# A change to a kernel

A Trainium2 kernel in raw Bass. Each change is traced through the code before it is run; then its result is given, and at the end why.

## The inputs

From the reference program:

~~~python
D_MODEL = 1024
BATCH = 1
SEQ = 512
DEPTH = 1
PLE_DIM = 256
EPS = 1e-6
GM_WIDTH = 512
GM_GROUPS = 8
GM_CHUNK = 128
HG_HEADS = 4
HG_KEY = 128
HG_VAL = 128
HG_CHUNK = 64
HG_KW = HG_HEADS * HG_KEY
HG_VW = HG_HEADS * HG_VAL
IN_SPLITS = [GM_WIDTH, GM_WIDTH, HG_KW, HG_KW, HG_VW, HG_VW, D_MODEL, D_MODEL]
IN_COLS = sum(IN_SPLITS)
N_GROUPS = 4
EXP_PER_GROUP = 8
N_EXPERTS = N_GROUPS * EXP_PER_GROUP
TOP_K = 2
D_EXPERT = 512
MOE_BLOCK = 128
CHUNK = 64
Q_BLOCK = 128
SB_HEADS = 8
SB_HEAD_DIM = 64
SB_WIDTH = SB_HEADS * SB_HEAD_DIM
GLA_HEADS = 4
GLA_KEY_WIDTH = D_MODEL // 2
GLA_VALUE_WIDTH = D_MODEL
GLA_DK = GLA_KEY_WIDTH // GLA_HEADS
GLA_DV = GLA_VALUE_WIDTH // GLA_HEADS
GLA_GATE_RANK = 16
GLA_GATE_TAU = 16.0
D_FF = 4 * D_MODEL
SPLIT_SIZES = (SB_WIDTH, SB_WIDTH, SB_WIDTH,
               GLA_KEY_WIDTH, GLA_KEY_WIDTH, GLA_VALUE_WIDTH, GLA_VALUE_WIDTH, GLA_GATE_RANK,
               D_MODEL, D_MODEL)
_drawn_inputs = setup_inputs
def setup_inputs(seed=0):
    out = dict(first_inputs(seed))
    for name, value in second_inputs(seed + 1).items():
        if name != "x":
            out[name + "_2"] = value
    return out
def setup_inputs(seed=0):
    import zlib
    import numpy as np
    out = dict(_drawn_inputs(seed))
    spreads = {}
    factors = {'gm_ln_g': 8.0,
     'gm_ln_b': 27.722,
     'hg_lb_param': 4.399,
     'g_ple': 5.382,
     'norm_mix_2': 3.531,
     'b_gate_up_2': 3.983,
     'gla_norm_2': 21.502,
     'norm_mlp_2': 10.646,
     'norm_final_2': 8.046}
    for name, (base, spread) in spreads.items():
        noise = np.random.default_rng([zlib.crc32(name.encode()), seed]).standard_normal(out[name].shape)
        drawn = base * np.exp(spread * noise) if base else spread * noise
        out[name] = __import__('jax').numpy.asarray(drawn.astype(out[name].dtype))
    for name, factor in factors.items():
        out[name] = (out[name] * factor).astype(out[name].dtype)
    return out
~~~

## The kernel

This version passes the check below. Parts that the changes do not touch are left out, as marked.

~~~python
from contextlib import ExitStack
import concourse.bass as bass
from concourse import mybir
ALU = mybir.AluOpType
ACT = mybir.ActivationFunctionType
F32 = mybir.dt.float32
F32R = mybir.dt.float32r
I32 = mybir.dt.int32
U32 = mybir.dt.uint32
AX = mybir.AxisListType
ds = bass.ds
P = 128
EPS = 1e-6
HUGE = 3.0e38
class Gemm:
    def __init__(self, after, units, chunks, taker, ktiles=4):
        self.taker, self.other_taker = taker, bool(after) and after.taker != taker
        self.units, self.chunks, self.ktiles = units, chunks, ktiles
        self.chunk0 = after.chunk1 if after else 0
        self.tile0 = after.tile1 if after else 0
        self.chunk1 = self.chunk0 + units * chunks
        self.tile1 = self.tile0 + 4 * units
class Chain:
    def __init__(self, eng, sem):
        self.eng, self.sem, self.n = eng, sem, 0
        self.turn, self.per = None, 0
    def did(self, ins):
        ins.then_inc(self.sem, 1)
        self.n += 1
    def settle(self):
        self.eng.wait_ge(self.sem, self.n if self.turn is None else self.turn * self.per + self.n)
# ... lines 32 to 37 left out
def two_blocks(nc, A, out):
    T, D = A["x"].shape[1:]
    NT, KT = T // P, D // P
    GW = A["gm_ln_g"].shape[1]
    GG = A["gm_w_sp"].shape[1]
    GD = GW // GG
    HW = A["hg_norm_g"].shape[1]
    NH = HW // P
# ... lines 46 to 50 left out
    PD = A["p"].shape[3]
    SBH, SBD = 8, 64
    GR = A["w_gate_up_2"].shape[1]
    DV = A["gla_norm_2"].shape[1]
# ... lines 55 to 61 left out
    g_vi = Gemm(None, 2, 2, "act")
# ... lines 63 to 65 left out
    g_upa = Gemm(g_gb, 2, 1, "dve")
    g_upb = Gemm(g_upa, 2, 1, "dve")
    g_out = Gemm(g_upb, 2, 2, "dve")
    g_pg = Gemm(g_out, 2, 2, "act")
    g_ple = Gemm(g_pg, 2, 1, "dve", ktiles=PD // P)
# ... lines 71 to 75 left out
    g_pgla = Gemm(g_psb, 2, 2, "dve")
    g_out2 = Gemm(g_pgla, 2, 2, "dve")
    HALVES = 2
    FH = FF // HALVES
    g_ff = []
# ... lines 81 to 89 left out
    with ctx:
# ... lines 91 to 95 left out
        def sem(name):
            return ctx.enter_context(nc.semaphore(name))
# ... lines 98 to 111 left out
        eps_col = small("eps_col", [P, 1])
        one_col = small("one_col", [P, 1])
        lb_par = small("lb_par", [P, 2, NH])
# ... lines 115 to 117 left out
        hg_gain = small("hg_gain", [P, NH])
        gate_bias = small("gate_bias", [P, NH])
        gla_gain = small("gla_gain", [P, DV // P])
        ssq = small("ssq", [P, NT])
        rstd = small("rstd", [P, NT])
# ... lines 123 to 126 left out
        b_sp = small("b_sp", [GG, P])
# ... lines 128 to 134 left out
        act_hi = at("act_hi", 13, [P, KT, T], F32R)
        act_lo = at("act_lo", 21, [P, KT, T], F32R)
# ... lines 137 to 139 left out
        xn = at("xn", 45, [P, NT, D])
# ... lines 141 to 148 left out
        ga_fm = at("ga_fm", F + 24, [P, KT, T])
# ... lines 150 to 152 left out
        w_sp = at("w_sp", F + 40, [P, GG, P])
        w_spT = at("w_spT", F + 42, [P, GG, P])
        ln_g = at("ln_g", F + 44, [P, GW])
        ln_b = at("ln_b", F + 45, [P, GW])
# ... lines 157 to 164 left out
        rs_hg = at("rs_hg", F + 40, [P, T])
        head_sel = at("head_sel", F + 41, [P, NH, P])
# ... lines 167 to 213 left out
        p_tm = at("p_tm", F + 24, [P, NT, PD])
        pT_hi = at("pT_hi", F + 26, [P, PD // P, T], F32R)
# ... lines 216 to 255 left out
        bank = [ctx.enter_context(nc.psum_tensor(f"bank{b}", [P, 512], F32)) for b in range(8)]
        gb, mb = bank[:4], bank[4:]
        x_in = [sem(f"x_in{t}") for t in range(NT)]
        w_loaded = [sem(f"w_loaded{s}") for s in range(2)]
# ... lines 260 to 266 stand in the diff
        dve_own, act_own, pool_own = sem("dve_own"), sem("act_own"), sem("pool_own")
        lb_diff, lb_sig = sem("lb_diff"), sem("lb_sig")
# ... lines 269 to 277 left out
        hg_ss, hg_sd, hg_rs, hg_rsb, yb_done = (sem("hg_ss"), sem("hg_sd"), sem("hg_rs"),
                                                sem("hg_rsb"), sem("yb_done"))
        y_hi, y_lo = sem("y_hi"), sem("y_lo")
        AT_MERGED = 2 * NH
        AT_YO = AT_MERGED + KT
        AT_YG = AT_YO + NH
        AT_MIX = AT_YG + KT
        merged = sem("merged")
# ... lines 286 to 289 left out
        r_shift, r_pool = sem("r_shift"), sem("r_pool")
# ... lines 291 to 300 left out
        p_in, p_turned, p_hi, p_lo = sem("p_in"), sem("p_turned"), sem("p_hi"), sem("p_lo")
        x_ple = sem("x_ple")
# ... lines 303 to 321 left out
        ROWS_ONLY = (3, 6)
        def turned_before(n):
            return 2 * NT * (n - sum(m < n for m in ROWS_ONLY))
        def all_out(g):
            return g.tile1 + 4
# ... lines 327 to 333 left out
        def _(sp):
# ... lines 335 to 375 left out
            sp.wait_ge(w_lo_done, g_out.chunk1)
            sp.wait_ge(route_pad, 1)
# ... lines 378 to 382 left out
            def load_piece(j, e0, free):
                q = j % 2
                if free is not None:
                    sp.wait_ge(moe_pe, free)
# ... lines 387 to 394 left out
                sp.dma_start(ring[j][:, :, :], src).then_inc(ring_in[j // 2], 16)
            sp.wait_ge(y_lo, AT_MERGED + KT)
            for j in range(12):
                load_piece(j, 0, None)
            for t in range(NT):
                sp.wait_ge(n_xn, NT + t + 1)
                sp.dma_start(h2_dram[t * P:(t + 1) * P, :], xn[:, t, :]).then_inc(h2_stored, 16)
# ... lines 402 to 406 left out
            sp.wait_ge(routed, 1)
            fullest = sp.value_load(most[0:1, 0:1], min_val=0, max_val=T)
            with sp.Fori(1, ROUNDS) as r:
                with sp.If(fullest > r * SLOTS):
                    with sp.Fori(0, PAIRS) as i:
                        for j in range(12):
                            load_piece(j, i * 2, i * 9 + r * (9 * PAIRS) + (9 + PIECE_USED[j]))
                    for s in range(2):
                        sp.wait_ge(y_stored[s], r * (16 * PAIRS // 2) + 16 * PAIRS // 2)
                    sp.sem_inc(round_done, 1)
            for t in range(NT):
                for c in range(2):
                    sp.dma_start(y_in[2 * t + c][:, :], y_dram[c * T + t * P:c * T + (t + 1) * P, :])\
                        .then_inc(y_back[t], 16)
            sp.dma_start(p_tm[:, :, :], A["p"][0, 0].rearrange("(t p) d -> p t d", p=P)).then_inc(p_in, 16)
            load_units(g_pg, A["w_pg"][0], 0)
            load_units(g_ple, A["w_ple"][0], 0)
            load_gain(3, A["g_final"])
            load_gain(4, A["norm_mix_2"][0])
            w_in2 = A["w_in_2"][0]
# ... lines 427 to 430 left out
            sp.wait_ge(low_pad, 1)
            sp.dma_start(low_f[:, :, 0:GR], w_in2[:, 9 * 512:9 * 512 + GR]
                         .rearrange("(k p) n -> p k n", p=P)).then_inc(low_in, 16)
            sp.dma_start(gate_up[:, :], A["w_gate_up_2"][0]).then_inc(low_in, 16)
# ... lines 435 to 446 left out
            for t in range(NT):
                sp.wait_ge(n_xn, 6 * NT + t + 1)
                sp.dma_start(out_dram[t], xn[:, t, :]).then_inc(out_stored, 16)
            sp.wait_ge(out_stored, 16 * NT)
        @block.gpsimd
        def _(pool):
            own = Chain(pool, pool_own)
            pool.dma_start(lb_par[:, :, :], A["hg_lb_param"].rearrange("l (h p) -> p l h", p=P),
                           allow_slow_non_contiguous=True).then_inc(params_in, 16)
            pool.dma_start(hg_gain[:, :], A["hg_norm_g"][0].rearrange("(h p) -> p h", p=P),
                           allow_slow_non_contiguous=True).then_inc(params_in, 16)
            pool.dma_start(gate_bias[:, :], A["b_gate_up_2"][0].rearrange("(h p) -> p h", p=P),
                           allow_slow_non_contiguous=True).then_inc(params_in, 16)
            pool.dma_start(gla_gain[:, :], A["gla_norm_2"][0].rearrange("(h p) -> p h", p=P),
                           allow_slow_non_contiguous=True).then_inc(params_in, 16)
            pool.dma_start(w_sp[:, :, :], A["gm_w_sp"][0].rearrange("g t s -> t g s")).then_inc(params_in, 16)
            pool.dma_start(b_sp[:, :], A["gm_b_sp"][0]).then_inc(params_in, 16)
            for t, name in ((ln_g, "gm_ln_g"), (ln_b, "gm_ln_b")):
                pool.dma_start(t[:, :], A[name].broadcast_to([P, GW])).then_inc(params_in, 16)
            own.did(pool.memset(ident[:, :], 0.0))
            own.did(pool.memset(earlier[:, :], 1.0))
            own.did(pool.memset(group_sel[:, :], 1.0))
            own.did(pool.iota(level_mask[:, 0, :], pattern=[[0, P]], base=0, channel_multiplier=1))
            own.did(pool.iota(level_mask[:, 1, :], pattern=[[1, P]], base=0, channel_multiplier=0))
            own.settle()
            pool.affine_select(out=ident[:, :], in_=ident[:, :], compare_op=ALU.not_equal, fill=1.0,
                               base=0, pattern=[[-1, P]], channel_multiplier=1).then_inc(const_pool, 1)
            pool.affine_select(out=earlier[:, :], in_=earlier[:, :], compare_op=ALU.is_gt, fill=0.0,
                               base=0, pattern=[[1, P]], channel_multiplier=-1).then_inc(const_pool, 1)
            pool.memset(ones[:, :], 1.0).then_inc(const_pool, 1)
            pool.memset(eps_col[:, :], EPS).then_inc(const_pool, 1)
            pool.memset(one_col[:, :], 1.0).then_inc(const_pool, 1)
            own.did(pool.affine_select(out=group_sel[:, :], in_=group_sel[:, :], compare_op=ALU.is_ge,
                                       fill=0.0, base=0, pattern=[[1, GW]], channel_multiplier=-GD))
            own.settle()
            pool.affine_select(out=group_sel[:, :], in_=group_sel[:, :], compare_op=ALU.is_ge, fill=0.0,
                               base=GD - 1, pattern=[[-1, GW]], channel_multiplier=GD)\
                .then_inc(const_pool, 1)
            pool.wait_ge(const_dve, 1)
            pool.affine_select(out=level_mask[:, 2, :], in_=level_mask[:, 2, :], compare_op=ALU.is_gt,
                               fill=0.0, base=0, pattern=[[1, P]], channel_multiplier=-1)\
                .then_inc(const_pool, 1)
            pool.wait_ge(params_in, 16 * 8)
            pool.affine_select(out=w_sp[:, :, :], in_=w_sp[:, :, :], compare_op=ALU.is_ge, fill=0.0,
# ... lines 491 to 506 left out
            pool.sem_inc(r_pool, 1)
            pool.wait_ge(w_lo_done, g_out.chunk1)
            pool.memset(route_f[:, :, :], 0.0).then_inc(route_pad, 1)
            pool.wait_ge(pe_tiles, 4 * g_out.chunk1)
# ... lines 511 to 517 left out
            pool.sem_inc(r_pool, 1)
# ... lines 519 to 617 left out
            pool.sem_inc(r_pool, 1)
        @block.scalar
        def _(act):
            own = Chain(act, act_own)
            def split_hi(c, s, ktiles=4):
                act.wait_ge(w_loaded[s], (c // 2 + 1) * 16 if isinstance(c, int) else c * 8 + (16 - 8 * s))
                if not isinstance(c, int) or c >= 2:
                    act.wait_ge(pe_tiles, (c - 1) * 4)
                act.activation(w_hi[s][:, 0:ktiles, :], w_stage[s][:, 0:ktiles, :], ACT.Copy)\
                    .then_inc(w_hi_done, 1)
            def evac_unit(last_chunk, put):
                for j in range(4):
                    act.wait_ge(pe_tiles, last_chunk * 4 + j + 1)
                    put(j).then_inc(evacuated, 1)
            def evac_f(dst, func, scale=1.0):
                return lambda j: act.activation(dst[:, j, :], gb[j][:, :], func, scale=scale)
# ... lines 634 to 653 stand in the diff
            split_hi(c + 1, 1)
            act.wait_ge(lb_diff, 1)
            act.activation(lb[:, :], lb_neg[:, :], ACT.Sigmoid).then_inc(lb_sig, 1)
            split_hi(c + 2, 0)
            evac_unit(c + 1, evac_f(v_tm, ACT.Gelu_apprx_tanh))
            split_hi(c + 3, 1)
            act.wait_ge(ln_var, 1)
            act.activation(ln_rstd[:, :], ln_mv[:, :, 1], ACT.Sqrt, bias=eps_col[:, 0:1]).then_inc(ln_sd, 1)
# ... lines 662 to 670 left out
            for b in range(2):
                act.wait_ge(wsp_turned, b + 1)
                act.activation(w_spT[:, 4 * b:4 * b + 4, :],
                               mb[b][:, :].rearrange("p (g t) -> p g t", g=4), ACT.Copy).then_inc(wspT_done, 1)
# ... lines 675 to 679 left out
            for h in range(NH):
                act.activation(b_fm[:, h, :], f_fm[:, h, :], ACT.Ln, bias=lb[:, h:h + 1],
                               scale=lb_not[:, h:h + 1]).then_inc(hg_log, 1)
# ... lines 683 to 687 left out
            act.activation(b_fm[:, :, :], kend_fm[:, :, :], ACT.Exp, scale=-1.0).then_inc(hg_exp, 1)
            for t in range(NT):
# ... lines 690 to 692 left out
                act.activation(attT[0:HC, t, :, 0:HC], diag[0:HC, :, 0:HC], ACT.Copy).then_inc(hg_att_out, 1)
                act.activation(attT[HC:P, t, :, HC:P], diag[HC:P, :, HC:P], ACT.Copy).then_inc(hg_att_out, 1)
                act.wait_ge(hg_att, 2 * t + 2)
                low = mb[2 * (t % 2) + 1][:, :].rearrange("p (h t) -> p h t", h=NH)
                act.activation(attT[0:HC, t, :, HC:P], low[0:HC, :, HC:P], ACT.Copy).then_inc(hg_att_out, 1)
            for t in range(NT):
                act.wait_ge(kend_turned, t + 1)
                act.activation(kend_tm[:, t, :], mb[t][:, :], ACT.Copy).then_inc(kend_done, 1)
# ... lines 701 to 707 left out
            for h in range(NH):
                act.wait_ge(hg_o, h + 1)
                act.activation(o_fm[:, h, :], mb[h][:, :], ACT.Copy).then_inc(hg_o_out, 1)
                act.activation(sq_fm[:, h, :], mb[h][:, :], ACT.Square).then_inc(hg_sq, 1)
            evac_unit(g_gb.chunk1 - 1, lambda j: act.activation(gb_fm[:, 4 + j, :], gb[j][:, :], ACT.Sigmoid))
            act.wait_ge(ya_done, NH)
            for h in range(NH):
                act.activation(act_hi[:, h, :], u_fm[:, h, :], ACT.Copy).then_inc(y_hi, 1)
            act.wait_ge(hg_ss, 1)
            act.activation(rs_hg[:, :], mb[0][:, :], ACT.Sqrt, bias=eps_col[:, 0:1], scale=1.0 / P)\
# ... lines 718 to 737 stand in the diff
            act.activation(logitT[:, :], mb[0][:, :], ACT.Copy).then_inc(lgT_out, 1)
            act.wait_ge(r_shift, 1)
# ... lines 740 to 760 left out
            main_round_done(act)
            fullest = act.value_load(most[0:1, 0:1], min_val=0, max_val=T)
            with act.Fori(1, ROUNDS) as r:
                with act.If(fullest > r * SLOTS):
                    experts_act(r)
            norm(2, lambda t: act.wait_ge(x_moe, t + 1))
            split_hi(g_pg.chunk0, 0)
            split_hi(g_pg.chunk0 + 1, 1)
            act.wait_ge(p_turned, 2)
            for b in range(2):
                act.activation(pT_hi[:, b, :], mb[b][:, :], ACT.Copy).then_inc(p_hi, 1)
            split_hi(g_pg.chunk0 + 2, 0)
            evac_unit(g_pg.chunk0 + 1, lambda j: act.activation(sg_tm[:, j, 0:512], gb[j][:, :], ACT.Sigmoid))
            split_hi(g_pg.chunk0 + 3, 1)
# ... lines 775 to 781 stand in the diff
            units = ([(g_qk, 0, evac_f(sbq, ACT.Copy)), (g_qk, 1, evac_f(sbk, ACT.Copy)),
                      (g_vv, 0, evac_f(sbv, ACT.Copy)),
                      (g_vv, 1, lambda j: act.activation(gv_tm[:, j, 0:512], gb[j][:, :], ACT.Copy)),
                      (g_vv, 2, lambda j: act.activation(gv_tm[:, j, 512:D], gb[j][:, :], ACT.Copy))])
# ... lines 786 to 808 left out
            act.activation(low_hi[:, :, :], low_f[:, :, :], ACT.Copy).then_inc(low_split, 1)
            act.wait_ge(low_z, 1)
            act.activation(lowT[:, :], mb[0][0:GR, :], ACT.Copy).then_inc(lowT_done, 1)
            for h in range(NH):
# ... lines 813 to 817 left out
                act.activation(la_sum[:, h, :], la_sum[:, h, :], ACT.Ln, bias=one_col[:, 0:1]).then_inc(la_act, 1)
# ... lines 819 to 836 left out
            for t in range(NT):
                act.wait_ge(gkend_turned, t + 1)
                act.activation(gkend_tm[:, t, :], mb[t][:, :], ACT.Copy).then_inc(gkend_done, 1)
            for n in range(KT):
                h, o = n // 2, (go_a if n < 4 else go_b)
                act.wait_ge(gl_o, n + 1)
                act.activation(o[:, n % 4, :], mb[n % 2][:, :], ACT.Copy).then_inc(gl_o_out, 1)
                if n >= 4:
                    act.wait_ge(gl_ss, h - 1)
                act.activation(gsq[h % 2][:, n % 2, :], mb[n % 2][:, :], ACT.Square).then_inc(gl_sq, 1)
# ... lines 847 to 849 left out
            for u in range(4):
                dst = gs_fm if u < 2 else gg_fm
# ... lines 852 to 858 left out
            for h in range(4):
                act.activation(act_hi[:, h, :], sbq[:, h, :], ACT.Copy).then_inc(y_hi, 1)
            split_hi(g_psb.chunk0, 0)
            split_hi(g_psb.chunk0 + 1, 1)
            act.wait_ge(pe_tiles, 4 * g_psb.chunk1)
            for k in range(KT):
                o = go_a if k < 4 else go_b
                act.wait_ge(yg_done, k + 1)
                act.activation(act_hi[:, k, :], o[:, k % 4, :], ACT.Copy).then_inc(y_hi, 1)
# ... lines 868 to 870 left out
            split_hi(g_out2.chunk0, 0)
            split_hi(g_out2.chunk0 + 1, 1)
            act.wait_ge(pe_tiles, 4 * g_pgla.chunk1)
            for k in range(KT):
                act.wait_ge(mixed, k + 1)
# ... lines 876 to 882 stand in the diff
                    seen = u * 4 + (j + 1) + (4 * up.units * h - 4)
                    if not (h == 0 and isinstance(u, int) and u == 0):
                        act.wait_ge(hid_sq, seen)
                    act.activation(relu_t[j][:, :], gb[j][:, :], ACT.Relu).then_inc(evacuated, 1)
                for j in range(4):
                    act.wait_ge(evacuated, (u * 4) + up.tile0 + 4 + j + 1)
                    if h:
                        act.wait_ge(pe_tiles, 4 * g_ff[h - 1][1].chunk1)
                    act.activation(at_tile(hid_hi, u, j), relu_t[j][:, :], ACT.Square).then_inc(hid_hi_done, 1)
            for h, (up, down) in enumerate(g_ff):
# ... lines 893 to 902 left out
                relu_unit(h, up.units - 1, up.chunk1 - 1)
                split_hi(down.chunk0 + 1, 1)
# ... lines 905 to 911 stand in the diff
            def split_lo(c, s, ktiles=4):
                dve.wait_ge(w_hi_done, c + 1)
                dve.tensor_tensor(w_lo[s][:, 0:ktiles, :], w_stage[s][:, 0:ktiles, :],
                                  w_hi[s][:, 0:ktiles, :].bitcast(F32), ALU.subtract).then_inc(w_lo_done, 1)
            def split_los(g):
                n = g.units * g.chunks // 2
                if n == 1:
                    for s in range(2):
                        split_lo(g.chunk0 + s, s, g.ktiles)
                    return
                with dve.Fori(0, n) as i:
                    for s in range(2):
# ... lines 924 to 948 stand in the diff
                    put(j)
            dve.wait_ge(const_pool, 5)
# ... lines 951 to 954 left out
            dve.wait_ge(const_pool, 7)
# ... lines 956 to 963 left out
            dve.wait_ge(params_in, 16 * 8)
            dve.tensor_tensor(lb_neg[:, :], lb_par[:, 0, :], lb_par[:, 1, :], ALU.subtract).then_inc(lb_diff, 1)
            dve.wait_ge(lb_sig, 1)
            own.did(dve.tensor_scalar(lb_neg[:, :], lb[:, :], -1.0, None, ALU.add))
            dve.tensor_scalar(lb_not[:, :], lb[:, :], -1.0, 1.0, ALU.mult, ALU.add).then_inc(const_dve, 1)
            split_lo(2, 0)
            for t in range(NT):
                dve.wait_ge(evacuated, 4 + t + 1)
# ... lines 972 to 982 left out
            for t in range(NT):
# ... lines 984 to 988 left out
                dve.tensor_tensor(v_tm[:, t, :], v_tm[:, t, :], ln_b[:, :], ALU.add).then_inc(v_normed, 1)
# ... lines 990 to 1034 left out
            for t in range(NT - 1):
                for h in range(NH):
# ... lines 1037 to 1040 left out
                    else:
                        dve.wait_ge(hg_state, NH * (t - 1) + h + 1)
                        dve.scalar_tensor_tensor(s_hg[:, t, h, :], s_hg[:, t - 1, h, :], ln_stats[:, t, h:h + 1],
                                                 ds_h, ALU.mult, ALU.add).then_inc(hg_state, 1)
# ... lines 1045 to 1066 stand in the diff
                def both(j, u=u):
                    gate_tile(gb_fm, 4 * u + j, j)
                    dve.wait_ge(evacuated, g_upb.tile0 + 4 + 4 * u + j + 1)
                    dve.tensor_tensor(ga_fm[:, 4 * u + j, :], ga_fm[:, 4 * u + j, :], gb_fm[:, 4 * u + j, :],
# ... lines 1071 to 1079 stand in the diff
            split_lo(g_out.chunk0 + 2, 0)
            evac_unit(g_out.chunk0 + 1, lambda j: add_tile(0, j).then_inc(evacuated, 1))
            split_lo(g_out.chunk0 + 3, 1)
            evac_unit(g_out.chunk1 - 1, lambda j: add_tile(1, j).then_inc(evacuated, 1))
            norm(1)
            dve.wait_ge(rw_hi, 1)
            rest(route_lo[:, :, :], route_f[:, :, :], route_hi[:, :, :]).then_inc(rw_lo, 1)
# ... lines 1087 to 1089 left out
            dve.wait_ge(r_pool, 2)
# ... lines 1091 to 1093 left out
            def did(ins):
                own.did(ins)
                own.settle()
# ... lines 1097 to 1165 left out
            main_round_done(dve)
            fullest = dve.value_load(most[0:1, 0:1], min_val=0, max_val=T)
# ... lines 1168 to 1181 stand in the diff
                dve.wait_ge(p_hi, b + 1)
                rest(pT_lo[:, b, :], mb[b][:, :], pT_hi[:, b, :]).then_inc(p_lo, 1)
            split_lo(g_pg.chunk0 + 2, 0)
            split_lo(g_pg.chunk0 + 3, 1)
            split_los(g_ple)
            dve.wait_ge(evacuated, all_out(g_pg))
            for u in range(2):
                for j in range(4):
                    dve.wait_ge(pe_tiles, 4 * (g_ple.chunk0 + u) + j + 1)
                    if u or j >= 2:
                        dve.wait_ge(x_ple, 4 * u + j - 1)
                    dve.tensor_tensor(ple_t[j % 2][:, :], gb[j][:, :], sg_tm[:, j, u * 512:(u + 1) * 512], ALU.mult)\
                        .then_inc(evacuated, 1)
                    dve.wait_ge(evacuated, g_ple.tile0 + 4 + 4 * u + j + 1)
                    xt = x[:, j, u * 512:(u + 1) * 512]
                    dve.tensor_tensor(xt, xt, ple_t[j % 2][:, :], ALU.add).then_inc(x_ple, 1)
# ... lines 1198 to 1220 left out
            rest(low_lo[:, :, :], low_f[:, :, :], low_hi[:, :, :]).then_inc(low_split, 1)
# ... lines 1222 to 1314 left out
            for k in range(KT):
                dve.wait_ge(y_hi, AT_MIX + k + 1)
                rest(act_lo[:, k, :], gs_fm[:, k, :], act_hi[:, k, :]).then_inc(y_lo, 1)
            split_lo(g_out2.chunk0 + 2, 0)
            evac_unit(g_out2.chunk0 + 1, lambda j: add_tile(0, j).then_inc(evacuated, 1))
            split_lo(g_out2.chunk0 + 3, 1)
            evac_unit(g_out2.chunk1 - 1, lambda j: add_tile(1, j).then_inc(evacuated, 1))
            norm(5)
            def hidden_unit(h, u):
                for j in range(4):
                    seen = u * 4 + (4 * up.units * h + j + 1)
                    dve.wait_ge(evacuated, u * 4 + (up.tile0 + 4 + j + 1))
                    dve.tensor_tensor(relu_sq[j][:, :], relu_t[j][:, :], relu_t[j][:, :], ALU.mult)\
                        .then_inc(hid_sq, 1)
                for j in range(4):
# ... lines 1330 to 1332 left out
                    dst = [hidden[:, ds(u * 4 + j, 1), :].rearrange("p o t -> p (o t)") for hidden in (hid_lo, hid_hi)]
                    rest(dst[0], relu_sq[j][:, :], dst[1]).then_inc(hid_lo_done, 1)
            for h, (up, down) in enumerate(g_ff):
# ... lines 1336 to 1344 left out
                for u in range(down.units):
                    for c in range(2 if u == 0 else 1, down.chunks):
                        split_lo(down.chunk0 + u * down.chunks + c, c % 2)
                    if u + 1 < down.units:
                        split_lo(down.chunk0 + (u + 1) * down.chunks, 0)
                    evac_unit(down.chunk0 + (u + 1) * down.chunks - 1,
                              lambda j, u=u: add_tile(u, j).then_inc(evacuated, 1))
# ... lines 1352 to 1358 stand in the diff
                        s = n % 2
# ... lines 1360 to 1365 stand in the diff
                            for k in range(g.ktiles):
                                ka = kc * 4 + k
                                if fm:
                                    passes = ((hi[:, k, cols], a_hi[:, ka, :]), (hi[:, k, cols], a_lo[:, ka, :]),
                                              (lo[:, k, cols], a_hi[:, ka, :]))
                                else:
                                    passes = ((a_hi[:, ka, cols], hi[:, k, :]), (a_hi[:, ka, cols], lo[:, k, :]),
                                              (a_lo[:, ka, cols], hi[:, k, :]))
                                for n_pass, (left, right) in enumerate(passes):
                                    ins = pe.matmul(gb[j][:, :], left, right,
# ... lines 1376 to 1390 stand in the diff
                for q in range(2 * NT):
                    t, b = q // 2, q % 2
                    if b == 0:
                        pe.wait_ge(n_xn, NT * n + t + 1)
                    if q >= 4:
                        pe.wait_ge(n_lo, turned_before(n) + q - 3)
# ... lines 1397 to 1407 stand in the diff
                for g in range(4):
                    ins = turn(mb[b][:, g * P:(g + 1) * P], w_sp[:, 4 * b + g, :])
# ... lines 1410 to 1462 left out
            pe.wait_ge(hg_sq, NH)
            for h in range(NH):
# ... lines 1465 to 1481 stand in the diff
                    ins = pe.matmul(mb[0][:, :], left[:, k, :], right[:, k, :], start=(k == 0 and n == 0),
                                    stop=(k == KT - 1 and n == 2))
# ... lines 1484 to 1535 left out
            experts_pe(None)
            main_round_done(pe)
            fullest = pe.value_load(most[0:1, 0:1], min_val=0, max_val=T)
            with pe.Fori(1, ROUNDS) as r:
                with pe.If(fullest > r * SLOTS):
                    experts_pe(r)
            norm(2)
            pe.wait_ge(p_in, 16)
            for b in range(2):
# ... lines 1545 to 1554 stand in the diff
            pe.sem_inc(sb_o, 8)
            pe.sem_inc(sb_sig, 2)
            pe.sem_inc(sb_wT_done, 1)
# ... lines 1558 to 1647 left out
            pe.wait_ge(r_pool, 3)
            for h in range(NH):
                pe.matmul(mb[h][:, :], gsel[:, h, :], rs_gla[:, :], start=True, stop=True).then_inc(gl_rsb, 1)
# ... lines 1651 to 1661 stand in the diff
                gemm(down, fm=False, a_hi=hid_hi, a_lo=hid_lo)
_INS = ["x", "p", "g_mix", "w_in", "gm_ln_g", "gm_ln_b", "gm_w_sp", "gm_b_sp", "w_up_a", "hg_lb_param",
        "hg_norm_g", "w_up_b", "w_out", "g_ffn", "w_grp", "w_exp", "w1", "w3", "w2", "g_ple", "w_pg",
        "w_ple", "g_final", "norm_mix_2", "w_in_2", "w_gate_up_2", "b_gate_up_2", "gla_norm_2",
# ... lines 1666 to 1680 left out
~~~

## The check

Each version is built for the chip and then run in the instruction-level simulator with its race detector on. The run must end, and the outputs must be finite and agree with the reference within bounds. A version can fail by a data race, a semaphore race, a deadlock, NaN or inf, wrong values, a read of memory that it has not written, or a refusal by the build. The simulator fills memory that was never written with NaN and refuses most reads of bytes that still belong to an earlier tile. The race detector takes semaphore waits and drains, with what follows from them, as order. Queue order serves between TensorE's matmuls and transposes, except in the row-tile case below; on another engine it does not order a compute instruction's write after an earlier compute instruction's read, whatever the distance. It also counts as data races, when nothing orders them, two engines on one PSUM bank and 32-partition quadrant, reads included; two matmuls from different row tiles of one tiling mode into one bank and quadrant; and two Pool instructions in which different Q7 cores both read or both write the same 16 partitions, the cores being counted from each operand's start partition. A wait on an engine's compute instruction covers its earlier compute instructions. Most reads of SBUF or PSUM bytes last written under another tensor's name are refused, padding included.

## Change 1, to the kernel above

~~~diff
--- before.py
+++ after.py
@@ -260,7 +260,7 @@
         w_hi_done, w_lo_done = sem("w_hi_done"), sem("w_lo_done")
         pe_tiles = sem("pe_tiles")
         evacuated = sem("evacuated")
-        n_sq, n_var, n_sd, n_rstd = sem("n_sq"), sem("n_var"), sem("n_sd"), sem("n_rstd")
+        n_sd = sem("n_sd")
         n_xn, n_tp, n_hi, n_lo = sem("n_xn"), sem("n_tp"), sem("n_hi"), sem("n_lo")
         gain_in = sem("gain_in")
         const_pool, const_dve, params_in = sem("const_pool"), sem("const_dve"), sem("params_in")
@@ -634,20 +634,26 @@
             def at_tile(dst, u, j):
                 return dst[:, ds(u * 4 + j, 1), :].rearrange("p o t -> p (o t)")
             def norm(n, ready):
-                for t in range(NT):
+                def root(t):
                     ready(t)
-                    act.activation(xn[:, t, :], x[:, t, :], ACT.Square, accum_out=ssq[:, t:t + 1])\
-                        .then_inc(n_sq, 1)
-                act.wait_ge(n_var, n + 1)
-                act.activation(rstd[:, :], ssq[:, :], ACT.Sqrt).then_inc(n_sd, 1)
-                if n in ROWS_ONLY:
-                    return
-                for q in range(2 * NT):
-                    t, b = q // 2, q % 2
-                    act.wait_ge(n_tp, turned_before(n) + q + 1)
-                    act.activation(act_hi[:, 4 * b:4 * b + 4, t * P:(t + 1) * P],
-                                   mb[q % 4][:, :].rearrange("p (k t) -> p k t", k=4), ACT.Copy)\
-                        .then_inc(n_hi, 1)
+                    own.did(act.activation(xn[:, t, :], x[:, t, :], ACT.Square, accum_out=ssq[:, t:t + 1]))
+                    own.settle()
+                    act.activation(rstd[:, t:t + 1], ssq[:, t:t + 1], ACT.Sqrt, bias=eps_col[:, 0:1],
+                                   scale=1.0 / D).then_inc(n_sd, 1)
+                def high(t):
+                    if n in ROWS_ONLY:
+                        return
+                    for b in range(2):
+                        q = 2 * t + b
+                        act.wait_ge(n_tp, turned_before(n) + q + 1)
+                        act.activation(act_hi[:, 4 * b:4 * b + 4, t * P:(t + 1) * P],
+                                       mb[q % 4][:, :].rearrange("p (k t) -> p k t", k=4), ACT.Copy)\
+                            .then_inc(n_hi, 1)
+                root(0)
+                for t in range(1, NT):
+                    root(t)
+                    high(t - 1)
+                high(NT - 1)
             norm(0, lambda t: act.wait_ge(x_in[t], 16))
             c = g_vi.chunk0
             split_hi(c, 0)
@@ -718,20 +724,20 @@
                 .then_inc(hg_sd, 1)
             split_hi(g_upa.chunk0, 0)
             split_hi(g_upa.chunk0 + 1, 1)
+            split_hi(g_upb.chunk0, 0)
             for h in range(NH):
                 act.wait_ge(yb_done, h + 1)
                 act.activation(act_hi[:, 4 + h, :], o_fm[:, h, :], ACT.Copy).then_inc(y_hi, 1)
-            split_hi(g_upb.chunk0, 0)
             split_hi(g_upb.chunk0 + 1, 1)
-            split_hi(g_out.chunk0, 0)
-            split_hi(g_out.chunk0 + 1, 1)
-            act.wait_ge(pe_tiles, 4 * g_upb.chunk1)
-            for k in range(KT):
-                act.wait_ge(merged, k + 1)
-                act.activation(act_hi[:, k, :], ga_fm[:, k, :], ACT.Copy).then_inc(y_hi, 1)
+            for u in range(2):
+                split_hi(g_out.chunk0 + u, u)
+                act.wait_ge(pe_tiles, 4 * (g_upa if u == 0 else g_upb).chunk1)
+                for k in range(4 * u, 4 * u + 4):
+                    act.wait_ge(merged, k + 1)
+                    act.activation(act_hi[:, k, :], ga_fm[:, k, :], ACT.Copy).then_inc(y_hi, 1)
             split_hi(g_out.chunk0 + 2, 0)
             split_hi(g_out.chunk0 + 3, 1)
-            norm(1, lambda t: act.wait_ge(evacuated, all_out(g_out)))
+            norm(1, lambda t: act.wait_ge(evacuated, all_out(g_out) - NT + t + 1))
             act.wait_ge(route_in, 32)
             act.activation(route_hi[:, :, :], route_f[:, :, :], ACT.Copy).then_inc(rw_hi, 1)
             act.wait_ge(lgT_done, 1)
@@ -775,7 +781,7 @@
             split_hi(g_ple.chunk0, 0, g_ple.ktiles)
             evac_unit(g_pg.chunk1 - 1, lambda j: act.activation(sg_tm[:, j, 512:D], gb[j][:, :], ACT.Sigmoid))
             split_hi(g_ple.chunk0 + 1, 1, g_ple.ktiles)
-            norm(3, lambda t: act.wait_ge(x_ple, 2 * NT))
+            norm(3, lambda t: act.wait_ge(x_ple, NT + t + 1))
             norm(4, lambda t: act.wait_ge(n_xn, 3 * NT + t + 1))
             split_hi(g_qk.chunk0, 0)
             split_hi(g_qk.chunk0 + 1, 1)
@@ -876,7 +882,7 @@
                 act.activation(act_hi[:, k, :], gs_fm[:, k, :], ACT.Copy).then_inc(y_hi, 1)
             split_hi(g_out2.chunk0 + 2, 0)
             split_hi(g_out2.chunk0 + 3, 1)
-            norm(5, lambda t: act.wait_ge(evacuated, all_out(g_out2)))
+            norm(5, lambda t: act.wait_ge(evacuated, all_out(g_out2) - NT + t + 1))
             def relu_unit(h, u, chunk):
                 for j in range(4):
                     act.wait_ge(pe_tiles, chunk * 4 + j + 1)
@@ -905,7 +911,7 @@
                 with act.Fori(1, down.units * down.chunks // 2) as i:
                     for s in range(2):
                         split_hi(i * 2 + down.chunk0 + s, s)
-            norm(6, lambda t: act.wait_ge(evacuated, all_out(g_ff[-1][1])))
+            norm(6, lambda t: act.wait_ge(evacuated, all_out(g_ff[-1][1]) - NT + t + 1))
         @block.vector
         def _(dve):
             own = Chain(dve, dve_own)
@@ -924,25 +930,30 @@
                         split_lo(i * 2 + g.chunk0 + s, s, g.ktiles)
             def rest(dst, src, hi):
                 return dve.tensor_tensor(dst, src, hi.bitcast(F32), ALU.subtract)
-            def norm(n):
-                dve.wait_ge(n_sq, NT * (n + 1))
-                dve.tensor_scalar(ssq[:, :], ssq[:, :], 1.0 / D, EPS, ALU.mult, ALU.add).then_inc(n_var, 1)
-                dve.wait_ge(n_sd, n + 1)
-                dve.reciprocal(rstd[:, :], rstd[:, :]).then_inc(n_rstd, 1)
-                dve.wait_ge(n_rstd, n + 1)
+            def norm(n, before=lambda t: None):
                 dve.wait_ge(gain_in, 16 * (n + 1))
-                for t in range(NT):
+                def scale(t):
+                    before(t)
+                    dve.wait_ge(n_sd, NT * n + t + 1)
+                    own.did(dve.reciprocal(rstd[:, t:t + 1], rstd[:, t:t + 1]))
+                    own.settle()
                     dst = x if n == 3 else xn
                     dve.scalar_tensor_tensor(dst[:, t, :], x[:, t, :], rstd[:, t:t + 1], gain[:, :],
                                              ALU.mult, ALU.mult).then_inc(n_xn, 1)
-                if n in ROWS_ONLY:
-                    return
-                for q in range(2 * NT):
-                    t, b = q // 2, q % 2
-                    dve.wait_ge(n_hi, turned_before(n) + q + 1)
-                    rest(act_lo[:, 4 * b:4 * b + 4, t * P:(t + 1) * P],
-                         mb[q % 4][:, :].rearrange("p (k t) -> p k t", k=4),
-                         act_hi[:, 4 * b:4 * b + 4, t * P:(t + 1) * P]).then_inc(n_lo, 1)
+                def low(t):
+                    if n in ROWS_ONLY:
+                        return
+                    for b in range(2):
+                        q = 2 * t + b
+                        dve.wait_ge(n_hi, turned_before(n) + q + 1)
+                        rest(act_lo[:, 4 * b:4 * b + 4, t * P:(t + 1) * P],
+                             mb[q % 4][:, :].rearrange("p (k t) -> p k t", k=4),
+                             act_hi[:, 4 * b:4 * b + 4, t * P:(t + 1) * P]).then_inc(n_lo, 1)
+                scale(0)
+                for t in range(1, NT):
+                    scale(t)
+                    low(t - 1)
+                low(NT - 1)
             def evac_unit(last_chunk, put):
                 for j in range(4):
                     dve.wait_ge(pe_tiles, last_chunk * 4 + j + 1)
@@ -1045,22 +1056,23 @@
             for h in range(NH):
                 dve.wait_ge(y_hi, h + 1)
                 rest(act_lo[:, h, :], u_fm[:, h, :], act_hi[:, h, :]).then_inc(y_lo, 1)
+            def gate_tile(dst, k, j):
+                return dve.tensor_tensor(dst[:, k, :], dst[:, k, :], gb[j][:, :], ALU.mult).then_inc(evacuated, 1)
+            split_lo(g_upa.chunk0, 0)
             dve.wait_ge(hg_sd, 1)
             dve.reciprocal(rs_hg[:, :], rs_hg[:, :]).then_inc(hg_rs, 1)
-            split_los(g_upa)
+            split_lo(g_upa.chunk0 + 1, 1)
+            evac_unit(g_upa.chunk0, lambda j: gate_tile(ga_fm, j, j))
             for h in range(NH):
                 dve.wait_ge(hg_rsb, h + 1)
                 own.did(dve.scalar_tensor_tensor(o_fm[:, h, :], o_fm[:, h, :], hg_gain[:, h:h + 1], mb[h][:, :],
                                                  ALU.mult, ALU.mult))
                 own.settle()
                 dve.tensor_tensor(o_fm[:, h, :], o_fm[:, h, :], og_fm[:, h, :], ALU.mult).then_inc(yb_done, 1)
+            split_lo(g_upb.chunk0, 0)
             for h in range(NH):
                 dve.wait_ge(y_hi, NH + h + 1)
                 rest(act_lo[:, 4 + h, :], o_fm[:, h, :], act_hi[:, 4 + h, :]).then_inc(y_lo, 1)
-            def gate_tile(dst, k, j):
-                return dve.tensor_tensor(dst[:, k, :], dst[:, k, :], gb[j][:, :], ALU.mult).then_inc(evacuated, 1)
-            evac_unit(g_upa.chunk0, lambda j: gate_tile(ga_fm, j, j))
-            split_lo(g_upb.chunk0, 0)
             evac_unit(g_upa.chunk0 + 1, lambda j: gate_tile(ga_fm, 4 + j, j))
             split_lo(g_upb.chunk0 + 1, 1)
             for u in range(2):
@@ -1071,9 +1083,9 @@
                                       ALU.add).then_inc(merged, 1)
                 evac_unit(g_upb.chunk0 + u, both)
                 split_lo(g_out.chunk0 + u, u)
-            for k in range(KT):
-                dve.wait_ge(y_hi, AT_MERGED + k + 1)
-                rest(act_lo[:, k, :], ga_fm[:, k, :], act_hi[:, k, :]).then_inc(y_lo, 1)
+                for k in range(4 * u, 4 * u + 4):
+                    dve.wait_ge(y_hi, AT_MERGED + k + 1)
+                    rest(act_lo[:, k, :], ga_fm[:, k, :], act_hi[:, k, :]).then_inc(y_lo, 1)
             def add_tile(u, j, width=512):
                 xt = x[:, j, u * 512:(u + 1) * 512]
                 return dve.tensor_tensor(xt, xt, gb[j][:, :], ALU.add)
@@ -1168,14 +1180,14 @@
             with dve.Fori(1, ROUNDS) as r:
                 with dve.If(fullest > r * SLOTS):
                     experts_dve(r)
-            for t in range(NT):
+            def combine(t):
                 dve.wait_ge(y_back[t], 32)
                 own.did(dve.scalar_tensor_tensor(x[:, t, :], y_in[2 * t][:, :], gate1[:, t:t + 1], x[:, t, :],
                                                  ALU.mult, ALU.add))
                 own.settle()
                 dve.scalar_tensor_tensor(x[:, t, :], y_in[2 * t + 1][:, :], gate2[:, t:t + 1], x[:, t, :],
                                          ALU.mult, ALU.add).then_inc(x_moe, 1)
-            norm(2)
+            norm(2, combine)
             split_lo(g_pg.chunk0, 0)
             split_lo(g_pg.chunk0 + 1, 1)
             for b in range(2):
@@ -1352,7 +1364,7 @@
             norm(6)
         @block.tensor
         def _(pe):
-            def multiply(g, i, fm, a_hi, a_lo, per_body):
+            def multiply(g, i, fm, a_hi, a_lo, per_body, ready, after):
                 for u in range(per_body):
                     for kc in range(g.chunks):
                         n = u * g.chunks + kc
@@ -1360,6 +1372,7 @@
                         hi, lo = w_hi[s], w_lo[s]
                         pe.wait_ge(w_lo_done, i * (g.chunks * per_body) + (g.chunk0 + n + 1))
                         for j in range(4):
+                            ready(kc, j)
                             if kc == 0:
                                 pe.wait_ge(evacuated, i * (4 * per_body) + (g.tile0 + 4 * u + j + 1))
                             cols = slice(j * P, (j + 1) * P)
@@ -1376,15 +1389,16 @@
                                                     start=(kc == 0 and k == 0 and n_pass == 0),
                                                     stop=(kc == g.chunks - 1 and k == g.ktiles - 1 and n_pass == 2))
                             ins.then_inc(pe_tiles, 1)
-            def gemm(g, fm, a_hi=act_hi, a_lo=act_lo):
+                    after(u)
+            def gemm(g, fm, a_hi=act_hi, a_lo=act_lo, ready=lambda kc, j: None, after=lambda u: None):
                 if g.other_taker:
                     pe.wait_ge(evacuated, g.tile0 + 4)
                 per_body = 2 if g.chunks == 1 else 1
                 if g.units == per_body:
-                    multiply(g, 0, fm, a_hi, a_lo, per_body)
+                    multiply(g, 0, fm, a_hi, a_lo, per_body, ready, after)
                     return
                 with pe.Fori(0, g.units // per_body) as i:
-                    multiply(g, i, fm, a_hi, a_lo, per_body)
+                    multiply(g, i, fm, a_hi, a_lo, per_body, ready, after)
             def turn(dst, src):
                 return pe.transpose(dst, src, ident[:, :])
             def norm(n):
@@ -1397,11 +1411,16 @@
                     for k in range(4):
                         ins = turn(mb[q % 4][:, k * P:(k + 1) * P], xn[:, t, (4 * b + k) * P:(4 * b + k + 1) * P])
                     ins.then_inc(n_tp, 1)
+            def rows_split(n):
+                return lambda kc, j: kc == 0 and pe.wait_ge(n_lo, turned_before(n) + 2 * (j + 1))
+            def all_split(n):
                 pe.wait_ge(n_lo, turned_before(n) + 2 * NT)
+            def half_split(count):
+                return lambda kc, j: j == 0 and pe.wait_ge(y_lo, count + 4 * (kc + 1))
             pe.sem_inc(evacuated, 4)
             pe.wait_ge(const_pool, 6)
             norm(0)
-            gemm(g_vi, fm=False)
+            gemm(g_vi, fm=False, ready=rows_split(0))
             gemm(g_fquo, fm=True)
             pe.wait_ge(wsp_masked, 1)
             for b in range(2):
@@ -1465,17 +1484,20 @@
                 ins = pe.matmul(mb[0][32 * h:32 * h + 32, :], ones[:, 0:32], sq_fm[:, h, :], start=True, stop=True,
                                 skip_group_check=True)
             ins.then_inc(hg_ss, 1)
-            pe.wait_ge(hg_rs, 1)
-            pe.wait_ge(r_pool, 1)
-            for h in range(NH):
-                pe.matmul(mb[h][:, :], head_sel[:, h, :], rs_hg[:, :], start=True, stop=True).then_inc(hg_rsb, 1)
             pe.wait_ge(y_lo, NH)
-            gemm(g_upa, fm=True)
+            def spread_roots(u):
+                if u == 0:
+                    pe.wait_ge(hg_rs, 1)
+                    pe.wait_ge(r_pool, 1)
+                    for h in range(NH):
+                        pe.matmul(mb[h][:, :], head_sel[:, h, :], rs_hg[:, :], start=True, stop=True)\
+                            .then_inc(hg_rsb, 1)
+            gemm(g_upa, fm=True, after=spread_roots)
             pe.wait_ge(y_lo, 2 * NH)
             gemm(g_upb, fm=True, a_hi=act_hi[:, 4:8, :], a_lo=act_lo[:, 4:8, :])
-            pe.wait_ge(y_lo, AT_MERGED + KT)
-            gemm(g_out, fm=False)
+            gemm(g_out, fm=False, ready=half_split(AT_MERGED))
             norm(1)
+            all_split(1)
             pe.wait_ge(rw_lo, 1)
             for k in range(KT):
                 for n, (left, right) in enumerate(((route_hi, act_hi), (route_hi, act_lo), (route_lo, act_hi))):
@@ -1545,10 +1567,11 @@
                 for t in range(NT):
                     ins = turn(mb[b][:, t * P:(t + 1) * P], p_tm[:, t, b * P:(b + 1) * P])
                 ins.then_inc(p_turned, 1)
-            gemm(g_pg, fm=False)
+            gemm(g_pg, fm=False, ready=rows_split(2))
             pe.wait_ge(p_lo, 2)
             gemm(g_ple, fm=False, a_hi=pT_hi, a_lo=pT_lo)
             norm(4)
+            all_split(4)
             gemm(g_qk, fm=True)
             gemm(g_vv, fm=False)
             pe.wait_ge(evacuated, all_out(g_vv))
@@ -1651,11 +1674,10 @@
             gemm(g_gates, fm=True)
             pe.wait_ge(y_lo, AT_YO + 4)
             gemm(g_psb, fm=True)
-            pe.wait_ge(y_lo, AT_YG + KT)
-            gemm(g_pgla, fm=True)
-            pe.wait_ge(y_lo, AT_MIX + KT)
-            gemm(g_out2, fm=False)
+            gemm(g_pgla, fm=True, ready=half_split(AT_YG))
+            gemm(g_out2, fm=False, ready=half_split(AT_MIX))
             norm(5)
+            all_split(5)
             for h, (up, down) in enumerate(g_ff):
                 gemm(up, fm=True)
                 pe.wait_ge(hid_lo_done, (h + 1) * 4 * up.units)
~~~

### Trace

Step 1. Hunks in order.
- Semaphores `n_sq`, `n_var`, `n_rstd` go; `n_sd` stays.
- ScalarE `norm` becomes `root(t)`/`high(t)`, touching xn, ssq, rstd, act_hi, mb[q % 4], `act_own`, `n_sd`, `n_tp`, `n_hi`.
- ScalarE merge: `split_hi(g_upb.chunk0, 0)` moves before the `yb_done` waits, and merged tiles are split in two halves. The readiness waits of norm 1, 3, 5, 6 become per row tile.
- VectorE `norm` becomes `scale(t)`/`low(t)`, with `before(t)`.
- VectorE branch b: `split_lo` and `evac_unit` of g_upa move up; `rest` of merged tiles is per half.
- VectorE expert combine is called inside `norm(2, combine)`.
- TensorE `multiply`/`gemm` get `ready` and `after`. The n_lo wait leaves `norm` and becomes `rows_split`, `all_split` or `half_split`; `spread_roots` runs after unit 0 of g_upa. Call sites of g_vi, g_out, g_pg, g_pgla, g_out2 change.

Step 2. Removed semaphores. The printed code has no other use of the three names. The bodies of `load_gain` and other left-out lines are not visible, so nothing is concluded from them.

Step 3. ScalarE `root(t)`. Square writes xn[:, t] and accumulates ssq[:, t]. `own.did` and `own.settle` wait for it, then Sqrt reads ssq with `bias=eps_col[:, 0:1], scale=1.0 / D`. The value is sqrt(ssq/D + EPS), the same formula as before. eps_col comes from Pool's memset under const_pool. Does ScalarE wait for it before norm 0? The printed `root` waits only on x_in[t] and on its own chain. Lines 634 to 653 show no const_pool wait before `norm(0, ...)`, though the head of the scalar block is printed too, from `own = Chain(act, act_own)` to the defs, with no such wait either.

Step 4. Following step 3 further: Pool runs `pool.memset(eps_col[:, :], EPS).then_inc(const_pool, 1)` after eight DMA issues and an `own.settle()`. The first Sqrt on ScalarE follows x_in[0], then `own.settle()`. In the old code the Sqrt of norm 0 had no bias; EPS was added by VectorE as an immediate. The later use at ln_rstd was ordered through PE's `pe.wait_ge(const_pool, 6)`. In the new code, TensorE's wait reaches ScalarE only through n_tp in `high(0)`, which comes after `root(0)` and `root(1)`. VectorE has `dve.wait_ge(const_pool, 5)`, but nothing from VectorE reaches `root(0)` either. So the bias read in `root(0)` has no order with the memset. This is a read of eps_col unordered with its write: a race, and on an unlucky schedule a read of unwritten bytes. In time Pool's constants (memsets, two iotas, two affine_selects on 128 columns) compete with a 512 KiB x load plus a Square of 1024 columns; either may come first, but the missing edge exists on every schedule.

Step 5. Deadlock in the interleaved norm? VectorE runs scale0, scale1, low0, scale2, low1, scale3, low2, low3. ScalarE runs root0, root1, high0, root2, high1, root3, high2, high3. PE q=4 needs n_xn 3 (scale2) and n_lo 1 (low0, after high0, after root1). q=7 needs n_xn 4 and n_lo 4 (low1). Every wait points backward, so there is no cycle. `n_sd` thresholds NT*n+t+1 match four increments per norm.

Step 6. Norm 2 with combine: root(2) waits x_moe 3, given by combine(2) in scale(2), which follows low(0); low(0) needs high(0), after root(1), which needs x_moe 2 from scale(1). It proceeds. The gain wait, 48, now precedes combine; SP's printed run after the y_back loads holds only `load_gain(3...)` and `load_gain(4...)`, so load_gain(2) lies before them.

Step 7. Per-tile readiness. g_out: evacuated is tile0+8 = tile1 after unit 0, and tile1+t+1 after tile t of unit 1; all_out-NT+t+1 = tile1+t+1. x_ple reaches 4+t+1 when both halves of row t are added. Both are exact.

Step 8. Branch order. `split_hi(g_upb.chunk0, 0)` waits for pe_tiles through g_upa.chunk0. PE reaches it with y_lo 4 and `split_lo(g_upa.chunk0, 0)`, neither of which needs yb_done. Then `spread_roots(0)` needs hg_rs, incremented before VectorE's evac. Unit 1 waits for the four tiles VectorE has evacuated before its hg_rsb wait. No cycle forms.
Merged half 0 writes act_hi 0:4 after `4 * g_upa.chunk1`; g_upb reads 4:8. Half 1 waits for `4 * g_upb.chunk1`. `half_split(8)` gives y_lo 12 for kc=0 and 16 for kc=1, matching ka 0..3 and 4..7.

Step 9. The removed wait at the end of PE `norm`. Its call sites: norm 0 goes to g_vi with rows_split, reaching n_lo 8 at j=3 before later mb writes. Norms 1, 4 and 5 have all_split. Norm 2 is followed by `pe.wait_ge(p_in, 16)` and `turn(mb[b][:, t * P:(t + 1) * P], p_tm[...])` for b = 0, 1, and only then by `gemm(g_pg, ..., ready=rows_split(2))`.
Who still reads mb[0] and mb[1]? In norm 2, q=4 and q=5 wrote them. turned_before(2) = 16. The last PE wait, at q=7, is n_lo 16+4 = 20, covering q=0..3 only. `high(2)` on ScalarE and `low(2)` on VectorE read mb[0] and mb[1] for q=4, 5. n_xn 12 comes from scale(3), which precedes low(2), and root(3) precedes high(2). p_in is an SP load with no link to these reads.
So PE's p transpose writes mb[0] with nothing after ScalarE's and VectorE's reads of q=4. The Trainium skill's PSUM page treats a TensorE write and another engine's read on one bank and quadrant as a collision. On a prompt schedule the p data would also replace the h data that act_hi and act_lo take.

Step 10. Weighing. The missing order on mb[0]/mb[1] after norm 2 rests wholly on printed lines. The eps_col read in `root(0)` is earlier and also lacks an edge. Both are unordered accesses to the same memory; a NaN or unwritten read would need Pool to be late at norm 0. The forecast is a data race.

Verdict before the run: it fails with a data race (chance of passing: 3 in 100).

### Result

The version read memory that it had not written, or went out of bounds.

~~~text
RuntimeError: Attempt to read data for sbuf tensor eps_col_54 (id: 12) accessed memory that's uninitialized
~~~

## Trying a fix

Steps 3 and 4 found this: `eps_col_54` is read as bias in `root(0)` before Pool's memset. ScalarE must wait for `const_pool` 5 before norm 0, as VectorE does. Step 9's bank fault also needs mending: `n_lo` 22 before the `p_tm` turns.

~~~diff
--- before.py
+++ after.py
@@ -655,4 +655,5 @@
                     high(t - 1)
                 high(NT - 1)
+            act.wait_ge(const_pool, 5)
             norm(0, lambda t: act.wait_ge(x_in[t], 16))
             c = g_vi.chunk0
@@ -1563,4 +1564,5 @@
                     experts_pe(r)
             norm(2)
+            pe.wait_ge(n_lo, turned_before(2) + 6)
             pe.wait_ge(p_in, 16)
             for b in range(2):
~~~

The fourth and fifth increments of `const_pool` come from the memsets of `eps_col` and `one_col`, and Pool reaches them without waiting for ScalarE. `n_lo` 22 covers the reads of q=4 and q=5, the last on `mb[0]` and `mb[1]`, and `g_pg` keeps its row waits. Neither wait closes a cycle. The remaining risk lies in left-out lines: ScalarE's chain state after the expert loops, and the gain loads. A pass is likely. Chance of passing: 82 in 100.

The patched version failed with a data race.

~~~text
RaceCondition: Single-core race (core 0)
WRITE(xn_87) without proper synchronization with prior op READ(w_lo1_86) which is PE instruction #2826, but this WRITE is only synchronized with PE instructions through #2824.
Prior Instruction I-6419 :  PE Matmult out=[dt.float32@bank3_set:[[512, 128], [1, 512]]] in=[dt.float32r@w_lo1_86_set:[[2048, 128], [1, 512]], dt.float32r@pT_hi_178_set+384:[[1024, 128], [1, 128]]] start_tensor_calc=False stop_tensor_calc=False tile_size=(128, 128) tile_position=(0, 0) 
Current Instruction I-2038 : ACT Activation wait:S[x_ple]>=7 out=[dt.float32@xn_87_set+2048:[[4096, 128], [1, 1024]], dt.float32@ssq_63_set+2:[[4, 128], [1, 1]]] in=[dt.float32@x_tm_49_set+2048:[[4096, 128], [1, 1024]], 0, 1, 0] func=ActivationFunctionType.Square  update:S[act_own]++1
~~~

### A second try, on top of the first

The first two faults no longer show; a third, hidden by them, does. ScalarE's Square waits for `x_ple` 7, so it is norm 3's t=2, writing `xn_87` at offset 2048. The PE read is of `w_lo1_86` with `pT_hi` offset 384: j=3 of the last `g_ple` chunk. The message implies that the two tensors share bytes. `x_ple` 7 proves only tile j=2; the change turned `2 * NT` into `NT + t + 1`. Norms 1 and 5 escape because `high(0)` waits for PE transposes before `root(2)`; norms 3 and 6 return early from `high`. Norm 6 has the same slip. Rows 0 and 1 likely lie on `w_lo[0]`, whose reads ended a chunk earlier. The repair waits for the whole gemm's `pe_tiles` before row 2 and keeps the early rows.

~~~diff
--- before.py
+++ after.py
@@ -637,4 +637,6 @@
                 def root(t):
                     ready(t)
+                    if n in ROWS_ONLY and t == 2:
+                        act.wait_ge(pe_tiles, 4 * (g_ple if n == 3 else g_ff[-1][1]).chunk1)
                     own.did(act.activation(xn[:, t, :], x[:, t, :], ACT.Square, accum_out=ssq[:, t:t + 1]))
                     own.settle()
~~~

`pe_tiles` at `4 * chunk1` counts the j=3 tile of the last chunk, so every read of `w_lo[1]` precedes rows 2 and 3 in norms 3 and 6. PE reaches it needing only earlier evacuations, so no cycle forms, and later gemms cannot add to the count before this wait. The risk is what has not yet run: `half_split` in the second block, norms 5 and 6, and buffers whose addresses are left out. The odds favour a pass. Chance of passing: 83 in 100.

The patched version passed the check.

The run confirms that the patched version passes the check; it was not run on a chip. The patch cures the faults. In norms 3 and 6 row 2's Square now waits for the product's last tile on TensorE; row 3's own wait already implied that tile. The first Square now waits for Pool too; a wait before the Sqrt would do. `n_lo` 22 and norm 6's wait were not tested alone. That rows 0 and 1 lie on `w_lo[0]` is a guess at left-out lines. "Needing only earlier evacuations" is false: `multiply` also waits for `w_lo_done`. The first try named the chain state and the gain loads as the remaining risk; the fault that remained was the row wait of norm 3.

## Why change 1 failed

The deciding rule, from the Trainium skill's architecture page, is that engines run in parallel and synchronise only through semaphores. Before the change the Sqrt of norm 0 had no bias, because VectorE added EPS as an immediate.

The fault of the second run follows the same rule: a write over shared bytes must come after the last read of them, and a wait on one tile does not cover the next. Before the change, `act.wait_ge(x_ple, 2 * NT)` in norm 3 and `all_out(g_ff[-1][1])` in norm 6 held every row back until the last tile was out.

A chip has the same missing order and could use stale bytes as the bias, giving wrong `rstd` values (not run).

The trace in hindsight. Steps 3 and 4 found the cause of the first message. Step 10 misranked it. It said an unwritten read "would need Pool to be late at norm 0", treated that as remote, and put the later `mb` race in front.

Step 4 named the eight DMA issues, but left them out when it compared the times and found that "either may come first". Eight `pool.dma_start` calls, four of them `allow_slow_non_contiguous`, precede even the first memset, and the skill says Q7 cores build descriptors for DMAs issued from GpSimd. ScalarE needed only one row tile and one Square. Norm 0 also runs long before norm 2, so the `eps_col` fault would be met first whichever form it took.

Step 9's count holds. That race never showed in a run, because the wait for it went in with the first try.

Step 1 has a false detail: it lists `half_split` among the forms that the `n_lo` wait takes. `half_split` waits on `y_lo` and replaces the whole `y_lo` waits before `g_out`, `g_pgla` and `g_out2`.

Step 7 proved only the counts. It did not ask what the Square's write to `xn` might overlay, and the second run's race was there.

To carry over. When an immediate is replaced by a column that another engine fills, find the wait that orders that fill before the very first read, and count what stands ahead of the fill on its queue. If that wait is missing at kernel start, rank an uninitialized read above races met much later. When a wait for a whole product is cut to one per row, ask also which shared bytes the whole wait had protected.
